# A change to a kernel

A Trainium2 kernel in Tile. Each change is traced through the code before it is run; then its result is given, and at the end why.

## The inputs

From the reference program:

~~~python
D_MODEL = 1024
BATCH = 1
SEQ = 512
DEPTH = 2
CHUNK = 64
Q_BLOCK = 128
A_WIDTH = D_MODEL // 2
CONV_WIDTH = 31
B_WIDTH = D_MODEL // 2
LRU_BLOCKS = 8
LRU_BLOCK_DIM = B_WIDTH // LRU_BLOCKS
LRU_CONV_WIDTH = 4
LRU_C = 8.0
IN_WIDTH = 2 * A_WIDTH + 2 * B_WIDTH
DIFF_HEADS = D_MODEL // 128
DIFF_HEAD_DIM = 64
DIFF_V_DIM = 2 * DIFF_HEAD_DIM
QK_WIDTH = DIFF_HEADS * 2 * DIFF_HEAD_DIM
V_WIDTH = DIFF_HEADS * DIFF_V_DIM
ROPE_THETA = 10000.0
D_FF = ((8 * D_MODEL // 3 + 255) // 256) * 256
LN_EPS = 1e-5
DN_ALPHA = (2 * DEPTH) ** 0.25
DN_BETA = (8 * DEPTH) ** -0.25
N_EVEN = (DEPTH + 1) // 2
N_ODD = DEPTH // 2
NEG_INF = -1e30
HEAD_DIM = 64
H_SB = 4
H_FOX = 4
H_MLA = 4
H_DIL = 4
N_HEADS_OUT = H_SB + H_FOX + H_MLA + H_DIL
D_MIX = N_HEADS_OUT * HEAD_DIM
MLA_Q_LORA = 256
MLA_KV_LORA = 128
MLA_NOPE = 64
MLA_ROPE = 32
MLA_V = HEAD_DIM
DIL_BRANCHES = ((128, 1), (512, 4), (2048, 16))
N_BR = len(DIL_BRANCHES)
N_SB = 3 * H_SB * HEAD_DIM
N_GROUPS = 4
TOP_K = 2
def setup_inputs(seed=0):
    out = dict(first_inputs(seed))
    for name, value in second_inputs(seed + 1).items():
        if name != "x":
            out[name + "_2"] = value
    return out
def setup_inputs(seed=0):
    import zlib
    import numpy as np
    out = dict(_drawn_inputs(seed))
    spreads = {}
    factors = {'even_b_in': 3.58,
     'even_conv_b': 4.077,
     'even_cnorm_g': 5.371,
     'even_cnorm_b': 6.999,
     'even_lru_conv_b': 3.647,
     'even_b_a': 42.303,
     'even_b_x': 33.098,
     'odd_subln_g': 5.683,
     'b_forget_2': 8.0,
     'g_cq_2': 8.0,
     'g_ckv_2': 5.064,
     'g_head_2': 3.994,
     'b_group_2': 23.966,
     'b_expert_2': 8.0}
    for name, (base, spread) in spreads.items():
        noise = np.random.default_rng([zlib.crc32(name.encode()), seed]).standard_normal(out[name].shape)
        drawn = base * np.exp(spread * noise) if base else spread * noise
        out[name] = __import__('jax').numpy.asarray(drawn.astype(out[name].dtype))
    for name, factor in factors.items():
        out[name] = (out[name] * factor).astype(out[name].dtype)
    return out
~~~

## The kernel

This version passes the check below. Parts that the changes do not touch are left out, as marked.

~~~python
import math
from types import SimpleNamespace
from functools import partial
from itertools import cycle
from contextlib import ExitStack, contextmanager, nullcontext
import numpy as np
import concourse.bass as bass
import concourse.tile as tile
from concourse import mybir
from concourse._compat import with_exitstack
F32 = mybir.dt.float32
F32R = mybir.dt.float32r
BF16 = mybir.dt.bfloat16
I32 = mybir.dt.int32
AF = mybir.ActivationFunctionType
ALU = mybir.AluOpType
AX = mybir.AxisListType.X
PSUM = bass.MemoryType.PSUM
DRAM = bass.MemoryType.DRAM
P = 128
T = 512
NT = T // P
D = 1024
KD = D // P
DFF = 2816
ALPHA = math.sqrt(2.0)
LN_EPS = 1e-5
LAMBDA_INIT = 0.8 - 0.6 * math.exp(-0.3)
NEG = -1e30
NE = 16
DE = 512
MAXB = NE + 7
SUREB = 8
FG = (7, 7, 8)
# ... lines 35 to 54 left out
_CF = {}
def _consts():
    parts = []
    at = 0
    def add(name, a):
        nonlocal at
        a = np.asarray(a, np.float32).reshape(P, -1)
        _CF[name] = (at, a.shape[1])
        at += a.shape[1]
        parts.append(a)
# ... lines 65 to 79 left out
    add("iota", np.tile(f[None, :], (P, 1)))
# ... lines 81 to 83 left out
    add("some", np.tile(128.0 * np.arange(4)[None, :] + 0.5, (P, 1)))
# ... lines 85 to 101 left out
    return np.concatenate(parts, axis=1)
CONSTS = _consts()
class _Net:
    def __init__(self, ctx, tc, a, out):
# ... lines 106 to 113 left out
        self.psum = pool("psum", space=PSUM)
        self.n = 0
        self.xT = [self.keep.tile([P, KD, T], F32R, name=f"xT{i}") for i in range(2)]
        self.xs = [self.keep.tile([P, D], F32, name=f"x{i}") for i in range(NT)]
        self.lg = self.keep.tile([P, NT, 20], F32, name="lg")
        self.gates = self.keep.tile([P, 3, NT], F32, name="gates")
        self.raws, self.parts = [], []
# ... lines 121 to 130 left out
        nc.vector.tensor_copy(self.identb, self.c("ident"))
        self.ident = self.c("ident")
# ... lines 133 to 140 left out
    def load_masks(self):
        nc = self.nc
        nf, nm = _CF["masks"]
        self.cb = self.const.tile([P, nm], BF16, name="cb")
        with self.tc.tile_pool(name="init", bufs=1) as pool:
            raw = pool.tile([P, nm // 2], F32, name="rawc")
            for h in range(2):
                cs = slice(h * nm // 2, (h + 1) * nm // 2)
                nc.scalar.dma_start(raw, self.a["consts"][:, nf + cs.start:nf + cs.stop])
                nc.vector.tensor_copy(self.cb[:, cs], raw)
    def c(self, name):
        o, n = _CF[name]
        return self.cf[:, o:o + n]
# ... lines 154 to 160 left out
    def uid(self, s):
        self.n += 1
        return f"{s}_{self.n}"
    def banks(self, **bufs):
        free = iter(range(8))
        self.bank = {tag: cycle([next(free) for _ in range(n)]) for tag, n in bufs.items()}
    def ps(self, tag):
        return self.psum.tile([P, T], F32, tag=f"bank{next(self.bank[tag])}", name=self.uid(tag))
    def sm(self, shape, dtype=F32, tag=None, bufs=None):
        tag = tag or "sm" + "x".join(map(str, shape)) + str(dtype)[-4:]
        return self.small.tile(shape, dtype, tag=tag, name=self.uid("sm"), bufs=bufs)
    def split(self, hi, lo, x, eng=None):
        ins = self.nc.scalar.activation(hi, x, AF.Copy)
        self.last_lo = (eng or self.nc.vector).tensor_sub(lo, x, hi)
        return ins
# ... lines 176 to 179 left out
    def ring_tiles(self, pool, raws, parts):
        self.raws = self.raws + [pool.tile([P, 2048], F32, name=self.uid("raw")) for _ in range(raws)]
        self.parts = self.parts + [tuple(pool.tile([P, 2048], F32R, name=self.uid("wpart")) for _ in range(2))
                                   for _ in range(parts)]
        self.at = [0, 0]
    @contextmanager
    def ring_order(self, order, pool=None):
        parts = self.parts
        more = [tuple(pool.tile([P, 2048], F32R, name=self.uid("wmore")) for _ in range(2))] if pool else []
        self.parts, self.at[1] = [(parts + more)[n] for n in order], 0
        yield
        self.parts, self.at[1] = parts, 0
    def after_norm(self, wait=True):
        return self.tc.issue_after(self.ln_end.ins) if wait and self.ln_end else nullcontext()
    def weights(self, ap, kk, meanwhile=None, wait=False, pieces=1):
# ... lines 195 to 199 left out
        for i in range(pieces):
            cs = slice(i * n // pieces, (i + 1) * n // pieces)
# ... lines 202 to 209 left out
        mm = self.nc.tensor.matmul
        mm(out, lhsT=ls[0], rhs=rs[0], start=start, stop=False)
        mm(out, lhsT=ls[0], rhs=rs[1], start=False, stop=False)
        mm(out, lhsT=ls[1], rhs=rs[0], start=False, stop=stop)
    def stationary(self, w, xT, cols, ps=None, toks=slice(0, T)):
        ps = self.ps("mm") if ps is None else ps
# ... lines 216 to 227 left out
    def first_group(self, items, xT, rows):
        turn0, turn1, gain = self.late_ln(rows, on_pool=True)
        with self.tc.manual_schedule(engines={self.nc.tensor.engine}):
# ... lines 231 to 233 left out
    def project(self, hT, chunks, kts, scale, tile_major):
        nc = self.nc
        for half in range(2):
            cs = slice(half * T, half * T + T)
# ... lines 238 to 242 left out
            last = half == 1 and tile_major
            order = [(w, i) for i in range(NT) for w in ws] if last else [(w, i) for w in ws for i in range(NT)]
            for (w, k0, kk), i in order:
                if ps[i] is None:
                    ps[i] = self.ps("mm")
                for k in range(kk):
                    self.mm3(ps[i], [h[:, k0 + k, i * P:(i + 1) * P] for h in hT], [t[:, k] for t in w],
                             k0 + k == 0, k0 + k == kts - 1)
                if k0 + kk == kts:
                    nc.vector.scalar_tensor_tensor(self.xs[i][:, cs], self.xs[i][:, cs], scale, ps[i],
                                                   op0=ALU.mult, op1=ALU.add)
                    if last:
                        yield i,
    def project_half(self, hT, half, chunk, scale, k0):
        w, n = self.weights(*chunk), chunk[1]
        for i in range(NT):
            x, ps = self.xs[i][:, half * T:half * T + T], self.ps("mm")
            for k in range(n):
                self.mm3(ps, [h[:, k0 + k, i * P:(i + 1) * P] for h in hT], [t[:, k] for t in w], k == 0, k == n - 1)
            self.nc.vector.scalar_tensor_tensor(x, x, scale, ps, op0=ALU.mult, op1=ALU.add)
    def project_tiles(self, hT, chunks, scale):
        ws = [self.weights(*c) for c in chunks]
        for i in range(NT):
            for half in range(2):
                x, ps, n = self.xs[i][:, half * T:half * T + T], self.ps("mm"), chunks[half][1]
                for k in range(n):
                    self.mm3(ps, [h[:, k, i * P:(i + 1) * P] for h in hT], [t[:, k] for t in ws[half]], k == 0, k == n - 1)
                self.nc.vector.scalar_tensor_tensor(x, x, scale, ps, op0=ALU.mult, op1=ALU.add)
            yield i,
    def ln_rows(self, li, t):
        self.nc.sync.dma_start(t, self.a["rows"][li:li + 1].to_broadcast([P, 2, D]))
# ... lines 274 to 284 stand in the diff
        nc.vector.tensor_scalar(rs, mv[:, 1:2], eps, None, op0=ALU.add)
        self.rsqrt(rs, 1)
        nc.vector.scalar_tensor_tensor(nm, mv[:, 0:1], -1.0, rs, op0=ALU.mult, op1=ALU.mult)
# ... lines 288 to 298 stand in the diff
        for h in range(2):
            ps = self.ps(bank)
            for f in range(4):
                nc.tensor.transpose(ps[:, f * P:(f + 1) * P], self.xs[i][:, (4 * h + f) * P:(4 * h + f + 1) * P],
                                    self.ident)
            for f in range(4):
                n, fs = 4 * h + f, slice(f * P, (f + 1) * P)
                g, b = self.col("ln_g", 8 * li + n), self.col("ln_b", 8 * li + n)
                if h:
                    nc.scalar.activation(bufs[h][:, fs], ps[:, fs], AF.Identity, bias=b, scale=g)
                else:
# ... lines 310 to 320 stand in the diff
        nc = self.nc
        mm = nc.tensor.matmul
        gb = self.ln_rows(li, self.raws[1].rearrange("p (a d) -> p a d", a=2))
        turned, stats = {}, {}
        def turn(i, h):
            ps, buf = self.ps("s"), self.grab()
            for f in range(4):
                fs = slice((4 * h + f) * P, (4 * h + f + 1) * P)
                nc.tensor.transpose(ps[:, f * P:(f + 1) * P], self.xs[i][:, fs], self.ident)
            if h:
                nc.scalar.activation(buf, ps, AF.Copy)
            else:
                nc.vector.tensor_copy(buf, ps)
            turned[i, h] = buf
        def logits(i):
            z = self.ps("o")[:, :20]
            for k in range(KD):
                mm(z, lhsT=turned[i, k // 4][:, k % 4 * P:(k % 4 + 1) * P], rhs=self.route_w[:, k, :20],
                   start=k == 0, stop=k == KD - 1)
            self.drop(turned[i, 0], turned[i, 1])
            rs, nm = stats[i]
            t = self.lg[:, i]
            nc.vector.scalar_tensor_tensor(t, self.route_sum[:, :20], nm, self.route_sum[:, 20:], op0=ALU.mult, op1=ALU.add)
            nc.vector.scalar_tensor_tensor(t, z, rs, t, op0=ALU.mult, op1=ALU.add)
        def norm(i):
            x = self.xs[i]
            rs, nm = stats[i]
            nc.scalar.activation(x, x, AF.Identity, bias=nm, scale=rs)
            nc.gpsimd.tensor_mul(x, x, gb[0])
            with self.tc.issue_after(self.last_rsqrt.ins):
                nc.gpsimd.tensor_add(x, x, gb[1])
        for i in range(NT):
            fs = steps(i)
            n = len(fs) // 2
            for f in fs[:n]:
                f()
            if i:
                turn(i - 1, 1)
            for f in fs[n:]:
                f()
# ... lines 361 to 367 stand in the diff
        logits(NT - 1)
        norm(NT - 1)
    def late_ln(self, buf, bank="s", on_pool=False):
        def turn(i):
            self.ln_turned(NT - 2 + i, self.late_li, [buf[:, i, :T], buf[:, i, T:]], bank)
            self.ln_end = self.last_lo
            self.hold = i == 0
        def gain():
            g, b = self.ln_rows(self.late_li, buf)
            eng = self.nc.gpsimd if on_pool else self.nc.vector
            with self.tc.issue_after((self.last_rsqrt if on_pool else self.ln_end).ins):
                for x in self.xs:
# ... lines 380 to 400 stand in the diff
        for h in range(2):
            self.split(self.xT[0][:, 2 * g + h], self.xT[1][:, 2 * g + h], x[:, h * T:(h + 1) * T])
    def load_x(self):
        for i in range(NT):
            self.nc.scalar.dma_start(self.xs[i], self.a["xtok"][:, i * D:(i + 1) * D])
    def ffn(self, l, li):
        nc, tc, a, xT = self.nc, self.tc, self.a, self.xT
        with tc.tile_pool(name=f"ffn{l}", bufs=1) as pool, self.ring_order(((0, 1, 2, 3), (2, 3, 0, 1))[l], pool):
            rows = pool.tile([P, 2, D], F32, name=self.uid("rows"))
            m0 = 0
            for g, n in enumerate(FG):
                hT = [pool.tile([P, n, T], F32R, tag=f"h{i}", name=self.uid("h")) for i in range(2)]
                m = 0
                while m < n:
                    first = g == 0 and m == 0
                    step = 2 if first else 1
                    items = []
                    for j in range(step):
                        w = self.weights(a["gu"][l, m0 + m + j], KD, wait=not first, pieces=1 + first)
                        items += [(w, slice(0, P)), (w, slice(P, 2 * P))]
                    ps = self.first_group(items, xT, rows) if first else self.stationary_group(items, xT)
                    for j in range(step):
                        s = pool.tile([P, T], F32, tag="silu", name=self.uid("silu"), bufs=2)
                        nc.scalar.activation(s, ps[2 * j], AF.Silu)
                        nc.vector.tensor_mul(s, s, ps[2 * j + 1])
                        self.split(hT[0][:, m + j], hT[1][:, m + j], s)
                    m += step
                chunks = []
                for half in range(2):
                    src = a["down"][l, g, half]
                    cs, k = [], 0
                    while k < n:
                        kk = min(4, n - k)
                        cs.append((src[:, k * T:(k + kk) * T], kk))
                        k += kk
                    chunks.append(cs)
                last = g == len(FG) - 1
                gen = self.project(hT, chunks, n, ALPHA if g == 0 else 1.0, last)
                if last:
                    self.finish_ln(gen, li, [rows[:, n // 2, n % 2 * T:n % 2 * T + T] for n in range(4)])
                else:
                    for _ in gen:
                        pass
                m0 += n
    def conv_lru(self, li):
        nc, tc, a, xT = self.nc, self.tc, self.a, self.xT
        with tc.tile_pool(name="l0", bufs=1) as pool:
# ... lines 448 to 482 left out
        nc.scalar.activation(sg, pg, AF.Sigmoid, bias=self.col("b_in", 4 + j))
# ... lines 484 to 490 left out
        ps = self.ps("to"[j % 2])
# ... lines 492 to 505 left out
        nc.scalar.activation(e, ab, AF.Exp, scale=-1.0)
# ... lines 507 to 566 left out
    def conv_norm(self, pool, r, yT, meanwhile):
        nc = self.nc
        acc, rs, v, w = r.cv, r.aa[0], r.aa[1], r.aa[2]
# ... lines 570 to 583 left out
        nc.vector.tensor_scalar(v, pv, LN_EPS, None, op0=ALU.add)
        nc.scalar.activation(rs, v, AF.Ln)
        nc.scalar.activation(rs, rs, AF.Exp, scale=-0.5)
# ... lines 587 to 594 left out
    def diff_attention(self, li):
        nc, tc, a, xT = self.nc, self.tc, self.a, self.xT
        with tc.tile_pool(name="l1", bufs=1) as pool, self.ring_order((2, 3, 0, 1), pool):
# ... lines 598 to 603 left out
            with tc.manual_schedule(engines={nc.tensor.engine}):
# ... lines 605 to 620 left out
                turned = lambda hs: sum((self.diff_turned(heads[h], h, gcol) for h in hs), [])
# ... lines 622 to 624 left out
                last = lambda i: self.out_add(xT, range(4, 8), (14, 15), 0, 1.0, False, [i])
# ... lines 626 to 633 left out
        nc.vector.tensor_reduce(s, pr, axis=AX, op=ALU.add)
# ... lines 635 to 640 left out
        ps = {}
# ... lines 642 to 644 left out
                ps[j] = self.ps("mm")
# ... lines 646 to 653 left out
        ps = {}
# ... lines 655 to 657 left out
                ps[0] = self.ps("mm")
# ... lines 659 to 670 left out
    def diff_head(self, h, qk, v, nlam):
        nc = self.nc
        mm = nc.tensor.matmul
        r = SimpleNamespace()
        def scores(i):
# ... lines 676 to 680 left out
            mx, nm, pm = self.sm([P, 2]), self.sm([P, 2]), []
# ... lines 682 to 724 left out
    def diff_turned(self, r, h, gcol):
        def f():
            pt = self.ps("t")
# ... lines 728 to 739 left out
        nc.scalar.activation(hi, ps, AF.Copy, scale=g)
        nc.vector.scalar_tensor_tensor(lo, ps, g, hi, op0=ALU.mult, op1=ALU.subtract)
    def weave(self, *lists):
        at = []
# ... lines 744 to 748 left out
        for _, _, _, f in sorted(at, key=lambda x: x[:3]):
# ... lines 750 to 761 left out
        for _ in range(4):
# ... lines 763 to 769 left out
    def done(self, n):
# ... lines 771 to 773 left out
        def half(h):
            raw = self.chunk_raw[n]
            m = raw.shape[-1]
            cs = slice(h * m // 2, (h + 1) * m // 2)
# ... lines 778 to 791 left out
    def mixing(self, l, li):
        nc, tc, a, xT = self.nc, self.tc, self.a, self.xT
        small = self.small
        with tc.tile_pool(name=f"mix{l}", bufs=1) as pool, tc.tile_pool(name=f"mixs{l}", bufs=4) as self.small:
# ... lines 796 to 810 left out
            with tc.manual_schedule(engines={tc.nc.tensor.engine}):
# ... lines 812 to 844 left out
                more = [f for i in (2, 3) for f in add((4, 5), 0, i)]
# ... lines 846 to 854 left out
        ps = {}
# ... lines 856 to 910 left out
    def exp_rows(self, s, nm, scale, n):
# ... lines 912 to 914 left out
        nc.vector.tensor_reduce(mx, r, axis=AX, op=ALU.max)
# ... lines 916 to 918 left out
        for j in range(n):
            cs = slice(j * (w // n), (j + 1) * (w // n))
            nc.scalar.activation(p[:, cs], s[:, cs], AF.Exp, bias=nm[:, j:j + 1], scale=scale)
        return p
    def transposed(self, p, n):
        nc = self.nc
        pt = self.ps("t")
        for c in range(n):
            nc.tensor.transpose(pt[:, c * P:(c + 1) * P], p[:, c * P:(c + 1) * P], self.ident)
        at = self.grab()
# ... lines 929 to 932 left out
        p, at, steps = {}, {}, []
        def s(n):
            p[n] = scores(*units[n])
        def t(n):
            at[n] = self.transposed(*p.pop(n))
# ... lines 938 to 946 left out
    def dilated(self, br, sec):
        nc = self.nc
        mm = nc.tensor.matmul
# ... lines 950 to 958 left out
        def end(h):
# ... lines 960 to 963 left out
        def scores(h):
            q, k = begin(h)
            s = self.ps("s")
            for i in range(NT):
                cs = slice(i * P, (i + 1) * P)
# ... lines 969 to 978 left out
        def scores2(h, i2):
            q, k = begin(h)
            s = self.ps("s")
            for i in (2 * i2, 2 * i2 + 1):
                c0 = (i % 2) * 256
                qs = q[:, i * P:(i + 1) * P]
# ... lines 985 to 1019 left out
    def merge_branches(self, ds):
# ... lines 1021 to 1023 left out
        def weights():
            nm = self.sm([P, NT, 4])
# ... lines 1026 to 1040 left out
        def add(b):
            o = v(b)[:, :, :, :64]
            nc.vector.tensor_mul(o, o, r.e[:, b].unsqueeze(3).to_broadcast([P, NT, 4, 64]))
            if b:
                nc.vector.tensor_add(v(0)[:, :, :, :64], v(0)[:, :, :, :64], o)
# ... lines 1046 to 1063 left out
        nc.vector.tensor_reduce(ss, sq, axis=AX, op=ALU.add)
# ... lines 1065 to 1075 left out
    def heads_transposed(self, l, g, att, oT):
        nc = self.nc
        def f(kt):
            pt = self.ps("t")
# ... lines 1080 to 1087 left out
    def out_add(self, oT, kts, ids, k0, scale, last, tiles=range(NT)):
        ps = {}
# ... lines 1090 to 1092 left out
                ps[0] = self.ps("mm")
# ... lines 1094 to 1104 left out
        ps = {}
# ... lines 1106 to 1110 left out
                ps[i] = self.ps("mm")
# ... lines 1112 to 1139 left out
    def mla_heads(self, l, mla):
# ... lines 1141 to 1143 left out
        def normed(f):
# ... lines 1145 to 1149 left out
            pt = self.ps("t")
# ... lines 1151 to 1158 left out
        def project(i):
            cs = slice(i * P, (i + 1) * P)
# ... lines 1161 to 1172 left out
        def turned(i):
            for b, dst in zip(qkt[i], (r.qT, r.kT)):
                pt = self.ps("t")
# ... lines 1176 to 1199 left out
    def forget_row(self, l, mla):
        nc = self.nc
        pt = self.ps("t")
        for i in range(NT):
            nc.tensor.transpose(pt[:4, i * P:(i + 1) * P], mla.mt[i][:, 416:420], self.ident)
        bufs = [self.grab() for _ in range(3)]
# ... lines 1206 to 1209 left out
        nc.scalar.activation(e, e, AF.Exp, scale=-1.0)
        nc.scalar.activation(e, e, AF.Ln, bias=1.0)
# ... lines 1212 to 1225 left out
        mm = nc.tensor.matmul
# ... lines 1227 to 1254 left out
    def stick_breaking(self, sec):
        nc = self.nc
        mm = nc.tensor.matmul
# ... lines 1258 to 1260 left out
        def scores(u):
# ... lines 1262 to 1265 left out
            s = ss[u] = self.ps("st"[u % 2])
# ... lines 1267 to 1269 left out
            nc.scalar.activation(e[:, :n], e[:, :n], AF.Exp, scale=-1.0)
            nc.scalar.activation(e[:, :n], e[:, :n], AF.Ln, bias=1.0)
# ... lines 1272 to 1298 left out
                self.vs.append(sec.v)
            self.head_norm(o[:, :256].rearrange("p (i c) -> p i c", i=NT), None, r.o4[:, :, h])
        skew = 2
        for u in range(len(units) + skew + 1):
            if u < len(units):
                n = NT - units[u][1]
                r.steps.append((0.21 * n, partial(scores, u)))
            if 0 <= u - skew < len(units):
                n = NT - units[u - skew][1]
                r.steps.append((0.21 * n * (n + 1) / 2, partial(sums, u - skew)))
            if 0 <= u - skew - 1 and units[u - skew - 1][1] == 0:
                r.steps.append((0.7, partial(values, units[u - skew - 1][0])))
        return r
    def moe(self, l, li, last):
        nc, tc = self.nc, self.tc
# ... lines 1314 to 1320 stand in the diff
            more = [self.pool.tile([P, D], F32, name=self.uid("raw")) for _ in range(6)]
            self.halves += halves[2:] + more + halves[:2]
            tile_ = lambda shape, dt, name: self.pool.tile(shape, dt, name=self.uid(name))
            self.gT, self.hT = ([tile_([P, k, P], F32R, name) for _ in range(2)] for k, name in ((KD, "gT"), (4, "hT")))
            self.h, self.y = tile_([P, T], F32, "hm"), tile_([P, D], F32, "ym")
            with tc.tile_pool(name=f"route{l}", bufs=1) as rp:
                self.route(rp)
            free = self.xT
            for c in range(2):
                self.parts.append([t[:, 4 * c:4 * c + 4].rearrange("p k n -> p (k n)") for t in free])
            with tc.tile_pool(name=f"last{l}", bufs=1) as rp:
                self.last_rows = rp.tile([P, 2, D], F32, name="rows") if last else None
                self.moe_blocks(li)
# ... lines 1334 to 1349 stand in the diff
        w = self.a[m][self.l, 0:1, c] if e is None else self.a[m][self.l, bass.ds(e, 1), c]
        n = q % 2 * D
        self.nc.sync.dma_start(self.halves[q], w[:, :, n:n + D].rearrange("e p n -> (e p) n"))
    def moe_split(self, q, eng=None):
        n = q % 2 * D
        self.split(*[t[:, n:n + D] for t in self.parts[q // 2]], self.halves[q], eng)
    def moe_part(self, i, k):
        return [t[:, k * T:(k + 1) * T] for t in self.parts[i]]
    def on_sync(self, name, b):
        o = {"expert": 0, "after": MAXB + 1, "fetch": 3 * MAXB + 3}[name] + b
        return self.nc.sync.value_load(self.tab[0:1, o:o + 1], min_val=0, max_val=NE - 1)
    def moe_turns(self, b):
        o = 2 * MAXB + 2 + b
        e = mybir.EngineType
        return (self.nc.values_load(self.tab[0:1, o:o + 1], engines=(e.Activation, e.DVE), min_val=0, max_val=1),
# ... lines 1365 to 1378 stand in the diff
        with tc.manual_schedule():
# ... lines 1380 to 1414 stand in the diff
        pt = self.ps("t")
        def up(p, i, k, cols=slice(0, T)):
            self.mm3(p[:, cols], [t[:, k] for t in gT], [w[:, cols] for w in self.moe_part(i + k // 4, k % 4)],
                     k == 0, k == KD - 1)
        def turn(n):
            for f in (2 * n, 2 * n + 1):
                nc.tensor.transpose(pt[:, f * P:(f + 1) * P], h[:, f * P:(f + 1) * P], self.ident)
        def parts(n):
            self.split(hT[0][:, 2 * n:2 * n + 2], hT[1][:, 2 * n:2 * n + 2],
                       pt[:, cs[n]].rearrange("p (f t) -> p f t", f=2))
        def down(c, n):
            for k in (2 * n, 2 * n + 1):
# ... lines 1427 to 1442 stand in the diff
        nc.scalar.activation(h, p1, AF.Silu)
# ... lines 1444 to 1457 stand in the diff
                turn(0)
# ... lines 1459 to 1495 stand in the diff
        t = lambda shape, dt=F32, pool=pool: pool.tile([P] + list(shape), dt, name=self.uid("rt"))
        bc = lambda x, n, shape: x.unsqueeze(n).to_broadcast([P] + list(shape))
        mm = nc.tensor.matmul
        counts = t([9, NE], BF16)
        v.memset(counts, 0.0)
        with self.tc.manual_schedule(engines={nc.sync.engine}):
            for i, qs in enumerate(((), (2, 3), (4, 5), range(6, 12))):
                nc.sync.dma_start(self.xd[i * P:(i + 1) * P, :], self.xs[i])
                for q in qs:
                    self.moe_fetch(q)
        lg = self.lg.rearrange("p i (r c) -> p (i r) c", c=4)
        fw = bc(self.c("firstw"), 1, [20, 4])
        def first_max(x):
            m, q, mark = t([20]), t([20]), t([20, 4])
            v.tensor_reduce(m, x, axis=AX, op=ALU.max)
            v.tensor_tensor(mark, x, bc(m, 2, [20, 4]), op=ALU.is_equal)
            v.tensor_mul(mark, mark, fw)
            v.tensor_reduce(q, mark, axis=AX, op=ALU.max)
            v.tensor_tensor(mark, mark, bc(q, 2, [20, 4]), op=ALU.is_equal)
# ... lines 1515 to 1522 left out
        m2, _, place = first_max(rest)
# ... lines 1524 to 1526 left out
        before = self.ps("mm")[:, :80]
# ... lines 1528 to 1530 left out
        before = before.rearrange("p (i e) -> p i e", e=NE)
# ... lines 1532 to 1535 left out
        v.tensor_reduce(d, ds, axis=AX, op=ALU.add)
        nc.scalar.activation(ge, ge, AF.Exp)
        last = nc.scalar.activation(d, d, AF.Exp)
        with self.tc.issue_after(last.ins):
            nc.scalar.preload_act_table_set("silu_and_others")
        r0, first = t([NT]), self.y[:, :T].rearrange("p (i s) -> p i s", i=NT)
        with self.tc.manual_schedule(engines={v.engine, nc.tensor.engine}):
            v.tensor_scalar(r0, counts[:, 4:8, 0], -float(T), float(T), op0=ALU.mult, op1=ALU.add)
            v.tensor_add(r0, r0, before[:, :NT, 0])
            v.tensor_tensor(first, bc(self.c("iota"), 1, [NT, P]), bc(r0, 2, [NT, P]), op=ALU.is_equal)
# ... lines 1546 to 1552 left out
            split = [tokens(0)]
            nb, end, one, st = (t([NE]) for _ in range(4))
            v.memset(one, 1.0)
            cmp = t([NE, 4])
            v.tensor_tensor(cmp, bc(before[:, NT], 2, [NE, 4]), bc(self.c("some"), 1, [NE, 4]), op=ALU.is_ge)
# ... lines 1558 to 1575 left out
            v.tensor_tensor(B, bc(bs, 2, [8, MAXB]), bc(self.c("iota")[:, :MAXB], 1, [8, MAXB]), op=ALU.is_equal)
# ... lines 1577 to 1580 left out
                v.tensor_tensor(L[:, c], bc(self.c("iota"), 1, [4, P]), bc(rk[:, c], 2, [4, P]), op=ALU.is_equal)
            pi = self.ps("mm")
# ... lines 1583 to 1587 left out
            gs, s, gates = t([NT]), t([NT]), self.gates
# ... lines 1589 to 1609 left out
            v.tensor_scalar(ch, self.c("iota")[:, :MAXB], 1.0, blocks, op0=ALU.add, op1=ALU.is_equal)
# ... lines 1611 to 1616 left out
            v.tensor_scalar(self.last_tok, self.c("some"), -1.0, tok, op0=ALU.mult, op1=ALU.add)
            v.tensor_scalar(bs, bs, 1.0, blocks, op0=ALU.add, op1=ALU.is_equal)
            v.tensor_mul(bs, bs, gates[:, :2].rearrange("p c i -> p (c i)"))
            v.tensor_add(gates[:, 2], bs[:, :NT], bs[:, NT:])
        nc.gpsimd.memset(self.y, 0.0)
        nc.gpsimd.indirect_dma_start(out=self.yd, in_=self.y, in_offset=None, bounds_check=2 * T - 1, oob_is_err=False,
                                     out_offset=bass.IndirectOffsetOnAxis(ap=at, axis=0))
    def moe_first(self, l, li):
# ... lines 1625 to 1630 left out
        for n, name in enumerate(("ln_g", "ln_b")):
            o, w = _COLS[name] + 8 * li, self.route_w[:, :, 20 * n:20 * n + 20]
            nc.sync.dma_start(w, self.a["w_route"][l].rearrange("p (k e) -> p k e", k=KD))
            nc.vector.tensor_mul(w, w, self.cols[:, o:o + KD].unsqueeze(2).to_broadcast([P, KD, 20]))
        ps = self.ps("o")[:, :40]
# ... lines 1636 to 1639 left out
        self.halves = [self.raws[0][:, n * D:(n + 1) * D] for n in range(2)]
# ... lines 1641 to 1643 left out
    def route_table(self, t, bc, nb, end, one, st, meanwhile):
        v = self.nc.vector
        nz, cz = t([NE]), t([NE])
        v.tensor_scalar(nz, nb, 0.5, None, op0=ALU.is_ge)
        v.tensor_tensor_scan(cz, one, nz, 0.0, op0=ALU.mult, op1=ALU.add)
        n1 = MAXB + 1
        cmp, eb, self.tab = self.y[:, T:T + n1 * NE].rearrange("p (a b) -> p a b", b=NE), t([4, n1]), t([4 * n1 + 1], I32, self.pool)
        row = bc(self.c("iota")[:, :n1], 2, [n1, NE])
        started = t([n1])
        v.tensor_tensor(cmp, bc(end, 1, [n1, NE]), row, op=ALU.is_le)
        v.tensor_reduce(eb[:, 0], cmp, axis=AX, op=ALU.add)
        v.tensor_tensor(cmp, bc(st, 1, [n1, NE]), row, op=ALU.is_le)
        v.tensor_mul(cmp, cmp, bc(nz, 1, [n1, NE]))
        v.tensor_reduce(started, cmp, axis=AX, op=ALU.add)
        meanwhile()
        v.tensor_tensor(cmp, bc(cz, 1, [n1, NE]), bc(started, 2, [n1, NE]), op=ALU.is_le)
        v.tensor_reduce(eb[:, 1], cmp, axis=AX, op=ALU.add)
        v.tensor_tensor(eb[:, 2, :MAXB], eb[:, 0, 1:], eb[:, 0, :MAXB], op=ALU.not_equal)
        v.tensor_scalar(cmp[:, :MAXB, 0], self.c("iota")[:, 1:n1], end[:, NE - 1:], None, op0=ALU.is_lt)
        v.tensor_mul(eb[:, 2, :MAXB], eb[:, 2, :MAXB], cmp[:, :MAXB, 0])
        v.scalar_tensor_tensor(eb[:, 3, :MAXB], eb[:, 1, 1:], NE - 0.5, eb[:, 2, :MAXB], op0=ALU.is_lt, op1=ALU.mult)
        v.tensor_scalar(eb[:, :2], eb[:, :2], NE - 1.0, None, op0=ALU.min)
        v.tensor_copy(self.tab[:, :2 * n1], eb[:, :2].rearrange("p a b -> p (a b)"))
# ... lines 1667 to 1677 stand in the diff
    usual = dict(mm=4, s=2, t=1, o=1)
    def part(k, f, banks=usual):
        if True:
            n.banks(**banks)
            f()
            if stop == k:
                [f() for f in n.late_ln(n.ring.tile([P, 2, D], F32, name="rows"))]
    n.late_ln, late = lambda *x, **k: 3 * [lambda *x: setattr(n, 'hold', False)], n.late_ln
    if stop is not None and stop > 100:
        l = 0
        if stop > 101:
            for g in range(4):
                n.load_xT(g)
            n.load_x()
            n.load_constants()
            n.load_masks()
            n.last_act = n.split(n.parts[0][0][:, :1], n.parts[0][1][:, :1], n.xs[0][:, 1:2])
        steps = {101: lambda: n.conv_lru(0), 102: lambda: n.ffn(0, 1), 103: lambda: n.diff_attention(2),
                 104: lambda: n.mixing(0, 4), 105: lambda: (n.mixing(0, 4), n.banks(**usual), n.moe(0, 5, False))}
        stop -= 200
        part(None, steps[stop + 200], {-95: MIX, -96: MIX, -97: DIFF}.get(stop, usual))
        n.late_ln = late
        n.banks(**usual)
        if stop != -96:
            [f() for f in n.late_ln(n.raws[0].rearrange("p (a d) -> p a d", a=2))]
        for i in range(NT):
            tc.nc.sync.dma_start(out[i * P:(i + 1) * P, :], n.xs[i])
# ... lines 1705 to 1719 left out
def _layout(i):
# ... lines 1721 to 1724 left out
    o["xtok"] = x.reshape(NT, P, D).transpose(1, 0, 2).reshape(P, NT * D)
# ... lines 1726 to 1757 left out
    order = np.concatenate([np.arange(256 * g, 256 * g + 256) for g in (3, 0, 2, 1)])
# ... lines 1759 to 1768 left out
    def put(name, v, at=0):
# ... lines 1770 to 1810 left out
~~~

## The check

Each version is built for the chip and then run in the instruction-level simulator with its race detector on. The run must end, and the outputs must be finite and agree with the reference within bounds. A version can fail by a data race, a semaphore race, a deadlock, NaN or inf, wrong values, a read of memory that it has not written, or a refusal by the build. The simulator fills memory that was never written with NaN and refuses most reads of bytes that still belong to an earlier tile. Tile gives a tile its slot at its first write; tiles of one tag take their slots in the order in which the code first writes them, while other ready work may be reordered; a deadlock over slots is found when the kernel is built. The race detector takes semaphore waits and drains, with what follows from them, as order. Queue order serves between TensorE's matmuls and transposes, except in the row-tile case below; on another engine it does not order a compute instruction's write after an earlier compute instruction's read, whatever the distance. It also counts as data races, when nothing orders them, two engines on one PSUM bank and 32-partition quadrant, reads included; two matmuls from different row tiles of one tiling mode into one bank and quadrant; and two Pool instructions in which different Q7 cores both read or both write the same 16 partitions, the cores being counted from each operand's start partition. A wait on an engine's compute instruction covers its earlier compute instructions. Most reads of SBUF or PSUM bytes last written under another tensor's name are refused, padding included.

## Change 1, to the kernel above

~~~diff
--- before.py
+++ after.py
@@ -274,11 +274,12 @@
         return t[:, 0], t[:, 1]
     def rsqrt(self, v, n):
         self.last_rsqrt = self.nc.gpsimd.tensor_tensor(v, v, self.half[:, :n], op=ALU.pow)
-    def ln_scale(self, src, eps):
-        nc = self.nc
-        st = self.sm([P, 2, 6])
-        for h in range(2):
-            nc.vector.bn_stats(st[:, h], src[h])
+    def ln_scale(self, i, eps, st=None):
+        nc = self.nc
+        if st is None:
+            st = self.sm([P, 2, 6])
+            for h, x in enumerate(self.x_halves(i)):
+                nc.vector.bn_stats(st[:, h], x)
         mv = self.sm([P, 2])
         nc.vector.bn_aggr(mv, st)
         rs, nm = self.sm([P, 1]), self.sm([P, 1])
@@ -288,11 +289,9 @@
         return rs, nm
     def x_halves(self, i):
         return [self.xs[i][:, h * T:(h + 1) * T] for h in range(2)]
-    def ln_norm(self, i, eps, src=None):
-        x = self.x_halves(i)
-        rs, nm = self.ln_scale(src or x, eps)
-        for o, s in zip(x, src) if src else [(self.xs[i], self.xs[i])]:
-            self.nc.scalar.activation(o, s, AF.Identity, bias=nm, scale=rs)
+    def ln_norm(self, i, eps, st=None):
+        rs, nm = self.ln_scale(i, eps, st)
+        self.nc.scalar.activation(self.xs[i], self.xs[i], AF.Identity, bias=nm, scale=rs)
     def ln_turned(self, i, li, bufs, bank="s"):
         nc = self.nc
         xT = self.xT
@@ -310,11 +309,11 @@
                     nc.vector.tensor_scalar(bufs[h][:, fs], ps[:, fs], g, b, op0=ALU.mult, op1=ALU.add)
             o = [t[:, 4 * h:4 * h + 4, i * P:(i + 1) * P] for t in xT]
             self.last_act = self.split(o[0], o[1], bufs[h].rearrange("p (f t) -> p f t", f=4))
-    def finish_ln(self, gen, li, bufs, eps=LN_EPS):
+    def finish_ln(self, gen, li, bufs, eps=LN_EPS, stats=None):
         self.late_li = li
         with self.tc.manual_schedule(engines={self.nc.tensor.engine}):
-            for i, *src in gen:
-                self.ln_norm(i, eps, *src)
+            for i, in gen:
+                self.ln_norm(i, eps, stats and stats[:, i])
                 if 1 <= i < NT - 1:
                     self.ln_turned(i - 1, li, bufs[2 * i - 2:2 * i])
     def route_norm(self, l, li, steps):
@@ -361,7 +360,7 @@
             if i:
                 logits(i - 1)
             turn(i, 0)
-            stats[i] = self.ln_scale(self.x_halves(i), LN_EPS)
+            stats[i] = self.ln_scale(i, LN_EPS)
             if i:
                 norm(i - 1)
         turn(NT - 1, 1)
@@ -380,21 +379,18 @@
                     eng.tensor_mul(x, x, g)
                     eng.tensor_add(x, x, b)
         return [partial(turn, i) for i in range(2)] + [gain]
-    def last_ln(self, gen, g, b, eps):
-        nc = self.nc
-        def finish(i):
-            for cs in [slice(0, D)] if i < 2 else [slice(0, T), slice(T, D)]:
-                x = self.xs[i][:, cs]
-                nc.vector.tensor_mul(x, x, g[:, cs])
-                (nc.vector if i % 2 else nc.gpsimd).tensor_add(x, x, b[:, cs])
-                nc.sync.dma_start(self.out[i * P:(i + 1) * P, cs], x)
+    def last_ln(self, g, b, eps):
+        nc = self.nc
         with self.tc.manual_schedule(engines={nc.tensor.engine, nc.gpsimd.engine, nc.vector.engine}):
-            for i, in gen:
-                self.ln_norm(i, eps)
-                if i != 1:
-                    finish(max(i - 1, 0))
-                if i == NT - 1:
-                    finish(i)
+            for i in range(NT):
+                self.ln_norm(i, eps, self.stats[:, i])
+            for i in range(NT):
+                eng = nc.vector if i % 2 else nc.gpsimd
+                for cs in [slice(0, D)] if i < 2 else [slice(0, T), slice(T, D)]:
+                    x = self.xs[i][:, cs]
+                    eng.tensor_mul(x, x, g[:, cs])
+                    eng.tensor_add(x, x, b[:, cs])
+                    nc.sync.dma_start(self.out[i * P:(i + 1) * P, cs], x)
     def load_xT(self, g):
         x = self.xs[g]
         self.nc.sync.dma_start(x, self.a["xT"][:, 2 * g * T:(2 * g + 2) * T])
@@ -1314,7 +1310,8 @@
         self.xd = self.dram.tile([T, D], F32, name=self.uid("xd"))
         self.yd = self.dram.tile([2 * T, D], F32, name=self.uid("yd"))
         with tc.tile_pool(name=f"moe{l}", bufs=1) as self.pool:
-            self.xg = [self.pool.tile([P, D], F32, name=self.uid("xg")) for _ in range(2)]
+            self.xg = self.pool.tile([P, D], F32, name=self.uid("xg"))
+            self.stats = self.pool.tile([P, NT, 2, 6], F32, name=self.uid("stats"))
             ring = self.raws, self.parts
             self.ring_tiles(self.pool, 1, 1)
             halves = [r[:, n * D:(n + 1) * D] for r in self.raws[1:] for n in range(2)]
@@ -1334,16 +1331,11 @@
         self.raws, self.parts = ring
         with tc.tile_pool(name=f"combine{l}", bufs=1) as pool:
             eps = LN_EPS / ALPHA ** 2
+            self.banks(mm=4, s=4)
             if last:
-                self.last_ln(self.combine(), self.last_rows[:, 0], self.last_rows[:, 1], eps)
+                self.last_ln(self.last_rows[:, 0], self.last_rows[:, 1], eps)
             else:
-                self.finish_ln(self.combine(), li, [pool.tile([P, T], F32, name=self.uid("turn")) for _ in range(4)], eps)
-    def combine(self):
-        self.bank["s"] = cycle((0, 1, 2, 3))
-        for i in range(NT):
-            for x, y in zip(self.x_halves(i), self.ym[i]):
-                self.nc.vector.scalar_tensor_tensor(x, y, self.gates[:, 2, i:i + 1], x, op0=ALU.mult, op1=ALU.add)
-            yield i,
+                self.finish_ln(((i,) for i in range(NT)), li, [pool.tile([P, T], F32, name=self.uid("turn")) for _ in range(4)], eps, self.stats)
     CHUNKS = [(m, c) for m in ("w1", "w3", "w2") for c in range(2)]
     def moe_fetch(self, q, e=None):
         m, c = self.CHUNKS[q // 2]
@@ -1365,14 +1357,14 @@
                 self.on_sync("fetch", b))
     def moe_gather(self, b):
         if b < MAXB:
-            self.nc.gpsimd.indirect_dma_start(out=self.xg[b % 2], out_offset=None, in_=self.xd,
+            self.nc.gpsimd.indirect_dma_start(out=self.xg, out_offset=None, in_=self.xd,
                                               in_offset=bass.IndirectOffsetOnAxis(ap=self.gidx[:, b:b + 1], axis=0))
-    def moe_turned(self, b):
+    def moe_turned(self):
         for h in range(2):
             ps = self.ps("s")
             for f in range(4):
                 self.nc.tensor.transpose(ps[:, f * P:(f + 1) * P],
-                                         self.xg[b % 2][:, (4 * h + f) * P:(4 * h + f + 1) * P], self.ident)
+                                         self.xg[:, (4 * h + f) * P:(4 * h + f + 1) * P], self.ident)
             yield ps.rearrange("p (f t) -> p f t", f=4)
     def moe_blocks(self, li):
         nc, tc = self.nc, self.tc
@@ -1380,35 +1372,29 @@
             e = self.on_sync("after", 0)
             for q in range(4):
                 self.moe_fetch(q, e)
-            for b in range(MAXB - 1):
+            for b in range(SUREB):
                 if b == 1:
                     if self.last_rows is not None:
                         self.ln_rows(li, self.last_rows)
-                    nblk = nc.values_load(self.tab[0:1, 4 * MAXB + 4:], min_val=SUREB, max_val=MAXB)
-                with (tc.If(nblk > b + 1) if b + 1 >= SUREB else nullcontext()):
-                    self.moe_block(b)
-            self.moe_block(None)
+                    self.nblk = nc.values_load(self.tab[0:1, 4 * MAXB + 4:], min_val=SUREB, max_val=MAXB)
+                self.moe_block(b)
     def moe_block(self, b):
         nc, tc = self.nc, self.tc
-        last = b is None
-        if last:
-            e = mybir.EngineType
-            was, fetch_was = nc.values_load(self.last_turn[0:1, :], engines=(e.Activation, e.DVE), min_val=0, max_val=1), None
-        else:
-            self.moe_gather(b + 2)
-            was, fetch_was = self.moe_turns(b - 1) if b else (None, None)
-        def replace(qs, at=b, turn=was, fetch=fetch_was):
-            with (tc.If(turn > 0) if at != 0 else tc.issue_after(self.routed.ins)):
+        was, fetch_was = self.moe_turns(b - 1) if b else (None, None)
+        will = None, None
+        def replace(qs, at=b, turn=was, fetch=fetch_was, more=True):
+            with (tc.If(turn > 0) if at else tc.issue_after(self.routed.ins)):
                 for q in qs:
-                    if at != 0 or q > 5:
+                    if at or q > 5:
                         self.moe_split(q)
-            if not last:
+            if more and at < MAXB - 1:
                 with (tc.If(fetch > 0) if at else nullcontext()):
                     e = self.on_sync("after", at)
                     for q in qs:
                         self.moe_fetch(q, e)
         def replace_first(qs):
-            replace(qs, b + 1, *will)
+            if b + 1 < MAXB:
+                replace(qs, b + 1, *will)
         p1, p3, py = self.ps("mm"), [self.ps("mm"), self.ps("o")], [self.ps("mm") for _ in range(2)]
         h, hT, y, gT = self.h, self.hT, self.y, self.gT
         cs = [slice(0, 256), slice(256, T)]
@@ -1427,16 +1413,68 @@
                 self.mm3(py[c], [t[:, k] for t in hT], self.moe_part(4 + c, k), k == 0, k == 3)
         def gate(n):
             nc.vector.tensor_mul(h[:, cs[n]], h[:, cs[n]], p3[n][:, cs[n]])
-        def add(*ns):
-            for n in ns:
-                i, c = divmod(n, 2)
-                nc.vector.scalar_tensor_tensor(self.xs[i], self.halves[n], self.gates[:, c, i:i + 1], self.xs[i],
-                                               op0=ALU.mult, op1=ALU.add)
+        def usual():
+            turned = list(self.moe_turned())
+            self.moe_gather(b + 2)
+            down(0, 0)
+            turn(1)
+            parts(1)
+            replace([11])
+            for n, ps in enumerate(turned):
+                self.split(*[t[:, 4 * n:4 * n + 4] for t in gT], ps)
+            down(1, 0)
+            for c in range(2):
+                down(c, 1)
+                nc.scalar.activation(y[:, c * T:(c + 1) * T], py[c], AF.Copy)
+                if c == 0:
+                    replace_first([2, 3])
+            nc.gpsimd.indirect_dma_start(out=self.yd, in_=y, in_offset=None, bounds_check=2 * T - 1, oob_is_err=False,
+                                         out_offset=bass.IndirectOffsetOnAxis(ap=self.sidx[:, b:b + 1], axis=0))
+        def add(n):
+            (i, c), r = divmod(n, 2), self.halves[n]
+            x, g = self.xs[i], self.gates[:, c, i:i + 1]
+            if n in (1, 3, 5):
+                nc.scalar.activation(r, r, AF.Copy, scale=g)
+                nc.gpsimd.tensor_add(x, x, r)
+            else:
+                nc.vector.scalar_tensor_tensor(x, r, g, x, op0=ALU.mult, op1=ALU.add)
+        def last():
+            down(0, 0)
+            turn(1)
+            parts(1)
+            replace([11], more=False)
+            S = self.moe_part(0, 0)[0].rearrange("p (i t) -> p i t", i=NT)
+            for i in range(NT):
+                nc.vector.tensor_scalar(S[:, i], self.c("iota"), self.last_tok[:, i:i + 1], None, op0=ALU.is_equal)
+            for n in range(5):
+                add(n)
+            down(1, 0)
+            order = self.bank["mm"]
+            self.bank["mm"] = cycle((4, 5, 6, 7, 0, 1, 2, 3))
+            ps = [[self.ps("mm") for _ in range(2)] for _ in range(NT)]
+            self.bank["mm"] = order
+            y = [t.rearrange("p (c k) t -> p c (k t)", c=2) for t in gT]
+            for c in range(2):
+                down(c, 1)
+                self.split(y[0][:, c], y[1][:, c], py[c])
+            for c in range(2):
+                for i in range(NT):
+                    for n in range(2):
+                        nc.tensor.matmul(ps[i][c], lhsT=S[:, i], rhs=y[n][:, c], start=n == 0, stop=n == 1)
+            add(5)
+            for i in range(NT):
+                for n, (x, p) in enumerate(zip(self.x_halves(i), ps[i])):
+                    nc.vector.scalar_tensor_tensor(x, p, self.gates[:, 2, i:i + 1], x, op0=ALU.mult, op1=ALU.add)
+                for n, x in enumerate(self.x_halves(i)):
+                    nc.vector.bn_stats(self.stats[:, i, n], x)
+                if i in (0, 1):
+                    add(6 + i)
         replace(range(4, 8))
-        if last:
-            for n in range(8):
-                i, c = divmod(n, 2)
-                nc.sync.dma_start(self.halves[n], self.yd[c * T + i * P:c * T + (i + 1) * P, :])
+        if b >= SUREB - 1:
+            with tc.If(self.nblk < b + 2):
+                for n in range(8):
+                    i, c = divmod(n, 2)
+                    nc.sync.dma_start(self.halves[n], self.yd[c * T + i * P:c * T + (i + 1) * P, :])
         for k in range(KD):
             up(p1, 0, k)
         replace([8])
@@ -1444,14 +1482,9 @@
         for k in range(KD):
             up(p3[0], 2, k, cs[0])
         gate(0)
-        if last:
-            S = self.moe_part(0, 0)[0].rearrange("p (i t) -> p i t", i=NT)
-            for i in range(NT):
-                nc.vector.tensor_scalar(S[:, i], self.c("iota"), self.last_tok[:, i:i + 1], None, op0=ALU.is_equal)
-            add(0, 1)
-        else:
+        if b + 1 < MAXB:
             will = self.moe_turns(b)
-            replace_first([0, 1])
+        replace_first([0, 1])
         for k in range(KD):
             up(p3[1], 2, k, cs[1])
             if k == 5:
@@ -1459,37 +1492,16 @@
                 parts(0)
         gate(1)
         replace([10, 9])
-        if last:
-            add(2, 3)
-        turned = [] if last else list(self.moe_turned(b + 1))
-        down(0, 0)
-        turn(1)
-        parts(1)
-        replace([11])
-        for n, ps in enumerate(turned):
-            self.split(*[t[:, 4 * n:4 * n + 4] for t in gT], ps)
-        down(1, 0)
-        if last:
-            add(4, 5)
-            self.bank["mm"] = cycle((4, 5, 6, 7, 0, 1, 2, 3))
-            self.ym = [[self.ps("mm") for _ in range(2)] for _ in range(NT)]
-            y = [t.rearrange("p (c k) t -> p c (k t)", c=2) for t in gT]
-            for c in range(2):
-                down(c, 1)
-                self.split(y[0][:, c], y[1][:, c], py[c])
-            for c in range(2):
-                for i in range(NT):
-                    for n in range(2):
-                        nc.tensor.matmul(self.ym[i][c], lhsT=S[:, i], rhs=y[n][:, c], start=n == 0, stop=n == 1)
-            add(6, 7)
-            return
-        for c in range(2):
-            down(c, 1)
-            nc.scalar.activation(y[:, c * T:(c + 1) * T], py[c], AF.Copy)
-            if c == 0:
-                replace_first([2, 3])
-        nc.gpsimd.indirect_dma_start(out=self.yd, in_=y, in_offset=None, bounds_check=2 * T - 1, oob_is_err=False,
-                                     out_offset=bass.IndirectOffsetOnAxis(ap=self.sidx[:, b:b + 1], axis=0))
+        if b < SUREB - 1:
+            usual()
+        elif b == MAXB - 1:
+            last()
+        else:
+            with tc.If(self.nblk > b + 1) as more:
+                usual()
+                self.moe_block(b + 1)
+            with more.Else():
+                last()
     def route(self, pool):
         nc = self.nc
         v = nc.vector
@@ -1667,11 +1679,6 @@
         for r in (2, 3):
             v.tensor_copy(self.tab[:, r * n1:(r + 1) * n1 - 1], eb[:, r, :MAXB])
         v.tensor_copy(self.tab[:, 4 * n1:], end[:, NE - 1:])
-        v.tensor_scalar(started[:, :MAXB], self.c("iota")[:, :MAXB], 2.0, end[:, NE - 1:], op0=ALU.add, op1=ALU.is_equal)
-        v.tensor_mul(started[:, :MAXB], started[:, :MAXB], eb[:, 2, :MAXB])
-        v.tensor_reduce(nz[:, :1], started[:, :MAXB], axis=AX, op=ALU.add)
-        self.last_turn = t([1], I32, self.pool)
-        v.tensor_copy(self.last_turn, nz[:, :1])
 @with_exitstack
 def tile_net(ctx: ExitStack, tc: tile.TileContext, a: dict, out: bass.AP, stop=None):
     n = _Net(ctx, tc, a, out)
~~~

### Trace

1. The hunks, in the diff's order.
- `ln_scale`/`ln_norm`: take `i` and an optional `st` of shape [P,2,6]; the `src` path goes.
- `finish_ln`: takes `stats` and unpacks `for i, in gen`. `route_norm`: call updated.
- `last_ln`: no generator; four norms, then scale, add and store, with Pool for even tiles and Vector for odd.
- `moe`: one `xg` instead of two; new `self.stats` [P,4,2,6] in pool `moe{l}`; `combine` removed; `banks(mm=4, s=4)`.
- `moe_gather`/`moe_turned`: single `xg`.
- `moe_blocks`: 8 sure blocks; `self.nblk` loaded at b=1.
- `moe_block`: `usual()` and `last()`; from b=7 an `If` holds `usual()` and a recursive `moe_block(b + 1)`, and its `Else` holds `last()`.
- `route_table`: `last_turn` removed.

2. `ln_norm`: `nc.vector.bn_aggr(mv, st)` takes `stats[:, i]`, [P,2,6], the same shape as the small tile. With `stats=None`, `stats and stats[:, i]` gives None and the old path runs. The printed generators (`project`, `project_tiles`) yield `i,`, so the unpack fits. Generators in the omitted lines cannot be checked.

3. `last_ln`: Pool runs `eng.tensor_mul(x, x, g)` and then the add on even tiles. Both work in SBUF, which suits Pool, and same-partition work stays on the same Q7 core. Vector takes odd tiles. Each store follows its add, and Tile puts in the semaphores.

4. Single `xg`: can gather b+2 overwrite rows of b+1 too early? `turned = list(self.moe_turned())` traces the eight transposes before `self.moe_gather(b + 2)`, so that write carries a dependency on those reads. Blocks 0, 1 and 7 all read first and gather second. The first gather is in omitted lines.

5. `self.halves` in the final block: `replace(range(4, 8))` splits old weights before the eight `yd` loads overwrite halves 0..7. For the final block, `eb[:, 2]` was multiplied by `is_lt` against `end`, so `will`'s turn is 0 there, and its fetch is 0 as well. Hence `replace_first([0, 1])` neither splits the `yd` rows as weights nor refetches over them. The load condition `nblk < b + 2` is true exactly when `last()` runs (nblk = b+1). At b=22 `will` stays `(None, None)` but `b + 1 < MAXB` is false, so it goes unused. Values hold.

6. `add`: n = 1, 3, 5 scale `r` in place on Scalar and add on Pool; `halves` and `xs` are SBUF, so Pool never touches PSUM. Every n from 0 to 7 is added once: 0–4, then 5, then 6 and 7. Could tile 3's statistics miss `add(6)` or `add(7)`? They come under `if i in (0, 1)`, before the i=3 trip computes its `bn_stats`. Closed.

7. `self.stats` is used after its pool ends: `self.raws, self.parts = ring` sits outside the `with`, and `finish_ln` reads stats inside pool `combine`. The `turn` tiles could land on those bytes. The earlier version read `last_rows` after its pool too, though it then put no tile in `combine`. A release that depends on all accessors would make a `turn` write wait for the `bn_aggr` of tile 3, which needs only stats and small tiles and can run earlier. There is a possible delay, but no cycle is shown.

8. PSUM tiles across the branch. `banks` gives mm = 0–3, s = 4,5, t = 6, o = 7. After the two `mm` tiles that `route` draws, a block draws `p1, p3 = self.ps("mm"), [self.ps("mm"), self.ps("o")]` and two `py`: banks 2, 3, 7, 0, 1; then `pt = self.ps("t")`, bank 6. The Trainium skill gives 8 banks of 2 KiB per partition, and each [P,512] fp32 tile fills one, so eight tags leave one slot per tag.

9. Blocks 0 to 6: `usual()` runs straight through; `turn(1)` and `parts(1)` finish `pt`, and the copies to `y` finish `py`, before the next block's first write. Tags 6, 0 and 1 rotate cleanly.

10. Block 7: `turn(0)` writes `pt` of block 7 into bank 6 before the `If`. Inside it, `usual()` writes columns 256–511, and `py` of block 7 gets banks 0 and 1 at `down(0, 0)` and `down(1, 0)`. Then `self.moe_block(b + 1)` is traced in the same body. Block 8 draws a new `pt` on `bank6`, and its `turn(0)` needs that slot. Has `pt` of block 7 had its last access? No: `with more.Else(): last()` follows in the trace and runs `turn(1)`, `parts(1)` and `down` on block 7's own `pt` and `py`. A release depends on all accessors, so it falls after the `Else`.

11. So block 8's first write of tag `bank6`, inside the `If`, waits for a release behind accesses in the `Else`, while the `Else` directly follows an `If` scheduled as one discrete unit. Tag `bank0` is the same: block 8's `py[0]` against block 7's, used again in the `Else`. At run time only one arm executes, but dependencies are recorded over the trace. Blocks 8 to 21 repeat the pattern; block 22 calls `last()` directly. Could the arms be treated as alternatives that restore slot state? No printed line does so. The earlier version kept each block's PSUM tiles inside one `If` body, with no later `Else` touching them.

12. Within one `last()`, the eight `ps` tiles use tags 4,5,6,7,0,1,2,3; `py` on 0 and 1 is read by the splits before the matmuls write, and `pt` by `parts(1)`. In block 22, which calls `last()` directly, no cycle there. `route_table`: `last_turn` lost its only reader, so its removal is harmless.

13. Weighing: the arithmetic, the weight turns, the single `xg` and the `stats` values close. The fault met first, while building, is the one-slot PSUM tags held from before the `If` into the `Else` while the recursive block in the `If` needs the same slots. The forecast is a slot deadlock at build; it would be avoided only if the builder counts the two arms separately. Second, and only possible, is the late read of `stats`.

Verdict before the run: it deadlocks (chance of passing: 36 in 100).

### Result

The version deadlocked.

~~~text
DeadlockException: Deadlock detected!
Tile t_1276_13939 (needed by I-14091, InstMatmult from kernel.py::1407) is waiting for a slot of tag 'bank6' of pool 'psum' (bufs=1); all of that tag's slots are held by t_1268_13652.
If the tiles on a line above must be live at the same time, raise bufs= for their tag or give some of them another tag.
  line 1814, in kernel: with tile.TileContext(nc) as tc:
~~~

## Trying a fix

Steps 10 and 11 found it: t_1276_13939 is block 8's `pt`, first written by I-14091 in `turn` (line 1407), and t_1268_13652 is block 7's, held in `bank6` for the `Else`. The `py` tiles need the same cure.

~~~diff
--- before.py
+++ after.py
@@ -165,6 +165,10 @@
         free = iter(range(8))
         self.bank = {tag: cycle([next(free) for _ in range(n)]) for tag, n in bufs.items()}
+        self.held = None
     def ps(self, tag):
-        return self.psum.tile([P, T], F32, tag=f"bank{next(self.bank[tag])}", name=self.uid(tag))
+        n = next(self.bank[tag])
+        if self.held:
+            return self.held[n]
+        return self.psum.tile([P, T], F32, tag=f"bank{n}", name=self.uid(tag))
     def sm(self, shape, dtype=F32, tag=None, bufs=None):
         tag = tag or "sm" + "x".join(map(str, shape)) + str(dtype)[-4:]
@@ -1370,4 +1374,5 @@
         nc, tc = self.nc, self.tc
         with tc.manual_schedule():
+            self.held = [self.psum.tile([P, T], F32, tag=f"bank{n}", name=self.uid("held")) for n in range(8)]
             e = self.on_sync("after", 0)
             for q in range(4):
~~~

All blocks now share eight PSUM tiles, one per tag, first written in block 0 outside every `If`; no block or `last()` waits for a slot inside the branches. Later writes are ordered by accesses to the same tile, as for `hT` and `gT`, and `banks` drops the tiles before the norm. The risks left are the fifteen nested branches, with each outer `was` register alive until its `Else`, and a race hidden so far. Passing is somewhat more likely than not. Chance of passing: 66 in 100.

The patched version passed the check.

The pass confirms that sharing eight PSUM tiles closes the slot deadlock; the patched version was not run on a chip. It cures the fault and keeps the recursion, and the nested branches and their `was` registers built. It gives up a fresh tile per draw, though each tag had one slot already. No run tested the cure of `py` or of the `ps` in `last()` alone. The message names no block; 7 and 8 are read from the code.

## Why change 1 failed

The rule is Tile's: a slot is freed only after all of a tile's accessors, and with `bufs=1` a later tile of the tag needs it. An access written in the outer `Else` comes after the whole `If`, so a tile drawn inside that `If` cannot wait for it. In the earlier kernel no later arm used a block's tiles: each block's `pt` was finished before the next block was written.

On a chip. The build stops while the instructions are being ordered, so no program exists and nothing reaches a chip.

The trace in hindsight. The forecast was right, and by the real cause, which steps 10 and 11 found.

One side remark in step 11 is false: "kept each block's PSUM tiles inside one `If` body". With `if b + 1 >= SUREB else nullcontext()`, blocks 0 to 6 and the final `moe_block(None)` were in no `If`. What protected them was that each block's tiles were finished before the next block was written.

Step 11's doubt about arms restoring slot state does not matter here: block 7's `pt` already holds `bank6` when the `If` begins. The possible second fault, the late read of `stats` in step 7, stands unchanged in the patched version, so it breaks nothing in the check. Steps 2 and 4 rested partly on left-out lines, and said so. Step 8's `mm` bank numbers did too without saying so: `route` draws `mm` tiles before the first block, and lines between them are left out, so where the cycle stands is not shown; `bank6` for `t` does not depend on it.

To carry over. When code is moved inside an `If`, by recursion or otherwise, list every tile first written before the `If` and used in it, and every tile first written before or in the `If` and used again in its `Else` or after it. Such a tile can keep its slot through the whole `If`, so check whether the rest of the body needs more tiles of that tag than the slots that are left.
